# A change to a kernel

A Trainium2 kernel in Tile. Each change is traced through the code before it is run; then its result is given, and at the end why.

## The inputs

From the reference program:

~~~python
D_MODEL = 1024
BATCH = 1
SEQ = 2048
DEPTH = 1
N_MEM = 256
D_MIX = D_MODEL
RET_WIDTH = D_MIX // 2
RET_HEADS = 4
RET_HEAD_DIM = RET_WIDTH // RET_HEADS
POOL_WIDTH = D_MIX - RET_WIDTH
POOL_WINDOWS = (2, 4, 8, 16)
POOL_GROUP = POOL_WIDTH // len(POOL_WINDOWS)
IN_COLS = 4 * RET_WIDTH + POOL_WIDTH
CHUNK = 128
ROPE_BASE = 10000.0
XA_HEADS = 4
XA_HEAD_DIM = D_MODEL // XA_HEADS
D_FF = ((8 * D_MODEL // 3 + 255) // 256) * 256
CONV_WIDTH = 3
EPS = 1e-6
kernel_name = "hybrid_retention_pool_trunk"
_drawn_inputs = setup_inputs
def setup_inputs(seed: int = 0) -> dict:
    key = jax.random.key(seed)
    ks = jax.random.split(key, 24)
    def nrm(k, shape, scale):
        return jax.random.normal(k, shape, jnp.float32) * scale
    L = DEPTH
    x = nrm(ks[0], (BATCH, SEQ, D_MODEL), 1.0)
    mem = nrm(ks[1], (BATCH, N_MEM, D_MODEL), 1.0)
    offs = jax.random.randint(ks[2], (BATCH, 1), 0, 1024, dtype=jnp.int32)
    positions = (offs + jnp.arange(SEQ, dtype=jnp.int32)[None, :]).astype(jnp.int32)
    return {
        "x": x,
        "mem": mem,
        "positions": positions,
        "mix_norm_g": 1.0 + nrm(ks[3], (L, D_MODEL), 0.02),
        "w_in": nrm(ks[4], (L, D_MODEL, IN_COLS), D_MODEL ** -0.5),
        "ret_gn_g": 1.0 + nrm(ks[5], (L, RET_WIDTH), 0.02),
        "pool_w": nrm(ks[6], (L, len(POOL_WINDOWS), POOL_GROUP, POOL_GROUP), POOL_GROUP ** -0.5),
        "pool_scale": 0.5 + nrm(ks[7], (L, POOL_WIDTH), 0.1),
        "w_out": nrm(ks[8], (L, D_MIX, D_MODEL), (2.0 * D_MIX) ** -0.5),
        "xa_norm_g": 1.0 + nrm(ks[9], (L, D_MODEL), 0.02),
        "mem_norm_g": 1.0 + nrm(ks[10], (D_MODEL,), 0.02),
        "xa_wq": nrm(ks[11], (L, D_MODEL, D_MODEL), D_MODEL ** -0.5),
        "xa_wkv": nrm(ks[12], (L, D_MODEL, 2 * D_MODEL), D_MODEL ** -0.5),
        "xa_wo": nrm(ks[13], (L, D_MODEL, D_MODEL), (2.0 * D_MODEL) ** -0.5),
        "ffn_norm_g": 1.0 + nrm(ks[14], (L, D_MODEL), 0.02),
        "ffn_w_up": nrm(ks[15], (L, D_MODEL, 2 * D_FF), D_MODEL ** -0.5),
        "ffn_conv_w": nrm(ks[16], (L, CONV_WIDTH, 2 * D_FF), CONV_WIDTH ** -0.5),
        "ffn_conv_b": nrm(ks[17], (L, 2 * D_FF), 0.01),
        "ffn_w_down": nrm(ks[18], (L, D_FF, D_MODEL), (2.0 * D_FF) ** -0.5),
        "final_norm_g": 1.0 + nrm(ks[19], (D_MODEL,), 0.02),
    }
def setup_inputs(seed=0):
    import zlib
    import numpy as np
    out = dict(_drawn_inputs(seed))
    spreads = {}
    factors = {'mix_norm_g': 4.544,
     'ret_gn_g': 8.0,
     'xa_norm_g': 8.0,
     'mem_norm_g': 8.0,
     'ffn_norm_g': 15.086,
     'ffn_conv_b': 30.091,
     'final_norm_g': 8.057}
    for name, (base, spread) in spreads.items():
        noise = np.random.default_rng([zlib.crc32(name.encode()), seed]).standard_normal(out[name].shape)
        drawn = base * np.exp(spread * noise) if base else spread * noise
        out[name] = __import__('jax').numpy.asarray(drawn.astype(out[name].dtype))
    for name, factor in factors.items():
        out[name] = (out[name] * factor).astype(out[name].dtype)
    return out
~~~

## The kernel

This version passes the check below. Parts that the changes do not touch are left out, as marked.

~~~python
import math
from contextlib import ExitStack, nullcontext
import concourse.bass as bass
import concourse.tile as tile
from concourse import mybir
from concourse._compat import with_exitstack
F32 = mybir.dt.float32
F32R = mybir.dt.float32r
I32 = mybir.dt.int32
AF = mybir.ActivationFunctionType
ALU = mybir.AluOpType
AX = mybir.AxisListType
P = 128
D = 1024
KT = D // P
SEQ = 2048
NMEM = 256
T = 1024
SUB = 512
NB = SEQ // T
NS = T // SUB
HEADS = 4
DFF = 2816
NF = DFF // P
# ... lines 25 to 56 left out
    def take(self, n=1):
        best = self.oldest(n)
        assert best is not None, "no room"
        i = best[1]
        for j in range(n):
            del self.freed[i + j]
        return Region(self, i, n)
# ... lines 64 to 67 left out
        at = arena.base + first * w
# ... lines 69 to 81 left out
    def take(self, n=1):
        fits = [(a.oldest(n), at) for at, a in enumerate(self.arenas) if a.oldest(n) is not None]
        assert fits, "no room"
        return self.arenas[min(fits)[1]].take(n)
# ... lines 86 to 91 left out
    def take(self, most=99):
        i = next(i for i in self.freed if i < most)
        self.freed.remove(i)
        r = self.one[i].take()
        r.back = lambda: self.freed.append(i)
        return r
@with_exitstack
def trunk(ctx, tc, xT, memT, pos, w_qkgu, w_v, wkv, wqT, wo, wout_r, wout_p, poolT, w_up, w_dn, vecs, consts, outT):
    nc = tc.nc
    pe, act, dve, pool, sp = nc.tensor, nc.scalar, nc.vector, nc.gpsimd, nc.sync
    cp = ctx.enter_context(tc.tile_pool(name="cp", bufs=1))
# ... lines 103 to 110 left out
    X = G[:, : 2 * KT * T].rearrange("p (j t) -> p j t", t=T)
# ... lines 112 to 115 left out
    B = Joined(Arena(G, 16 * T, 12, T), new_e(F32R))
# ... lines 117 to 120 left out
    R = cp.tile([P, 3 * T], F32, tag="R", name="R")
    Q = cp.tile([P, 3 * T], F32R, tag="Q", name="Q")
    S = [new_s(F32, j) for j in range(2)]
    raws = Places([(R, j * T) for j in range(3)] + [(r, 0) for r in S], T)
    prs = Places([(Q, j * T) for j in range(3)], T)
    vc = cp.tile([P, vecs.shape[1]], F32, tag="vecs", name="vecs")
    cs_t = cp.tile([P, consts.shape[1]], F32, tag="consts", name="consts")
# ... lines 128 to 134 left out
    pscale, gng = vec(4), vec(4)
# ... lines 136 to 140 left out
    def cst(n):
        nonlocal o
        o += n
        return cs_t[:, o - n : o]
    ident, one = cst(P), cst(1)
    dmat = [cst(P) for _ in range(HEADS)]
    xi, xi2, zeta = cst(HEADS), cst(HEADS), cst(HEADS)
    invf, half_pi, icnt = cst(1), cst(1), cst(16)
    lg = [math.log1p(-(2.0 ** (-5 - h))) for h in range(HEADS)]
# ... lines 150 to 157 left out
    state = cp.tile([P, HEADS, P], F32, tag="state", name="state")
    halo = cp.tile([P, 2 * NF, 2], F32, tag="halo", name="halo")
# ... lines 160 to 181 left out
    def tt(eng, out, a, b, op):
        return eng.tensor_tensor(out=out, in0=a, in1=b, op=op)
# ... lines 184 to 189 left out
    def bcast(v, n):
        return v.rearrange("p (a o) -> p a o", o=1).to_broadcast([P, v.shape[1], n])
    def split(src, hi, lo, g=None, kept=False):
        if g is None:
            one = act.activation(hi, src, AF.Copy)
            two = tt(dve, lo, src, hi.bitcast(F32), ALU.subtract)
        else:
            one = act.activation(hi, src, AF.Identity, scale=g)
            two = stt(lo, src, g, hi.bitcast(F32), ALU.mult, ALU.subtract)
        if kept:
            tc.keep_in_program_order(one)
        if kept == "both":
            tc.keep_in_program_order(two)
    def passes(ps, lhs, rhs, start, stop, more=False):
        (lh, ll), (rh, rl) = lhs, rhs
        pe.matmul(ps, lh, rh, start=start, stop=False, skip_group_check=more)
        pe.matmul(ps, lh, rl, start=False, stop=False, skip_group_check=more)
        latest[0] = pe.matmul(ps, ll, rh, start=False, stop=stop, skip_group_check=more)
    def new_raw():
        r = raws.take()
        r.free()
        return r.f
    def new_pair():
        r = prs.take()
        r.free()
        return r.r.rearrange("p (i n) -> p i n", i=2)
    def pairs(raw):
        out = []
        for h in range(2):
            r = raw[h] if isinstance(raw, list) else raw[:, h * SUB : (h + 1) * SUB]
            pr = new_pair()
            split(r, pr[:, 0], pr[:, 1])
# ... lines 222 to 226 left out
        for _ in range(3):
# ... lines 228 to 234 left out
    turned, chained = [], []
    latest = [None]
    def finish():
        for _ in behind[0]:
            pass
    def unit(raw, rhs, evac, order=range(KT)):
        units([raw if isinstance(raw, list) else pairs(raw)], rhs, [evac], order, lambda k: k)
    def units(weights, rhs, evacs, order, at):
        ps = [[single() if NS * n + s == 5 else mmps() for s in range(NS)] for n, _ in enumerate(weights)]
# ... lines 244 to 257 left out
    def load_tile(src, room=None):
        raw = new_raw() if room is None else room.f
        fetched[0] = sp.dma_start(raw, src.rearrange("p k n -> p (k n)"))
        return raw
# ... lines 262 to 264 left out
        ps = aux()
# ... lines 266 to 273 left out
    def spread(y, outs, keep=True, late=False):
# ... lines 275 to 278 left out
        at = 0
        one_pair = prs.take() if late else None
        for out in outs:
# ... lines 282 to 284 left out
            for i, v in enumerate((yh.bitcast(F32), yl)):
                di = d.r[:, i * SUB : i * SUB + n * P]
                last = tt(dve, di.rearrange("p (a b) -> p a b", a=n), ident.rearrange("p (o b) -> p o b", o=1).to_broadcast([P, n, P]), bcast(v[:, at : at + n], P), ALU.mult)
# ... lines 288 to 292 left out
            act.activation(out, ps, AF.Copy)
            at += n
        return last
    def spread_steps(y, outs):
# ... lines 297 to 301 left out
        for s in range(len(outs)):
            ds.append(prs.take())
            for i, v in enumerate((yh.bitcast(F32), yl)):
                di = ds[s].r[:, i * SUB : (i + 1) * SUB]
                tt(dve, di.rearrange("p (a b) -> p a b", a=n), ident.rearrange("p (o b) -> p o b", o=1).to_broadcast([P, n, P]), bcast(v[:, s * n : (s + 1) * n], P), ALU.mult)
        for _ in range(4):
            yield
        for out, d in zip(outs, ds):
            ps = aux()
            with tc.issue_after(latest[0].ins):
# ... lines 312 to 314 left out
            act.activation(out, ps, AF.Copy)
    def squares(k, src, s_ap, eng=dve, kept=False, bank=False):
        if k == 0:
            one = act.activation(s_ap, src, AF.Square)
        elif bank:
            q = auxp.tile([P, SUB], F32, tag="aux", name=nm("aux"))
            one = act.activation(q, src, AF.Square)
            tt(eng, s_ap, s_ap, q, ALU.add)
        else:
            q = TT.take()
            m = src.shape[-1]
            one = act.activation(q.f[:, :m], src, AF.Square)
            tt(eng, s_ap, s_ap, q.f[:, :m], ALU.add)
            q.free()
        if kept:
            tc.keep_in_program_order(one)
    def folded_weights():
# ... lines 332 to 336 left out
        own = [prs.take() for _ in range(2)]
# ... lines 338 to 345 left out
        memory, first = [raws.take() for _ in range(2)], new_raw()
        for q in range(4):
            to = memory[q // 2].f[:, q % 2 * SUB : (q % 2 + 1) * SUB].rearrange("p (k m) -> p k m", m=NMEM)
            sp.dma_start(to, memT.rearrange("(k p) m -> p k m", p=P)[:, 2 * q : 2 * q + 2])
            if q < 2:
                sp.dma_start(first[:, q * SUB : (q + 1) * SUB], wkv[0][:, 4 * q : 4 * q + 4].rearrange("p k n -> p (k n)"))
        second = load_tile(wkv[1])
        tc.keep_in_program_order(act.activation(warm.f[:, P : 2 * P], warm.f[:, :P], AF.Identity))
        lead = mmps()
        for _ in range(9):
# ... lines 356 to 361 left out
        def wide_pair(raw, parts=1):
            u, w = wide(), T // parts
            for i in range(parts):
                split(raw[:, i * w : (i + 1) * w], *(r[:, i * w : (i + 1) * w] for r in u))
            return u
        def row_pair(src):
            raw = new_raw()
            sp.dma_start(raw, src)
            return wide_pair(raw)
        u0 = wide()
        for k in range(KT):
            h, j = divmod(k, 4)
            split(memory[h].f[:, j * NMEM : (j + 1) * NMEM], mh[:, k], ml[:, k], memg[:, k : k + 1], kept="both")
            if k in (0, 3):
                at = slice(k // 3 * SUB, (k // 3 + 1) * SUB)
                split(first[:, at], u0[0][:, at], u0[1][:, at], kept="both")
# ... lines 378 to 380 left out
        def memory_norm():
            for r in memory:
                tc.keep_in_program_order(act.activation(r.f, r.f, AF.Square))
# ... lines 384 to 399 left out
        def keys(n):
            project(n)
            if n == 1:
                sp.dma_start(cs_t, consts)
                memory_norm()
            if n % 2:
# ... lines 406 to 409 left out
                split(v, kp4[:, n - 1 : n + 1, 0], kp4[:, n - 1 : n + 1, 1])
# ... lines 411 to 413 left out
        def memory_values(n):
            project(KT + n)
            if n % 2:
                split(bank[0].rearrange("p (n m) -> p n m", n=2), vp4[:, n - 1 : n + 1, 0], vp4[:, n - 1 : n + 1, 1])
# ... lines 418 to 429 left out
        def score_weights(h):
            dp = [row_pair(wqT[(2 * h + dt) * P : (2 * h + dt + 1) * P, :]) for dt in range(2)]
            for k2 in range(KT // 2):
                ps = mmps()
                for j in range(2):
                    for dt in range(2):
                        k = 2 * k2 + j
                        passes(ps[:, j * NMEM : (j + 1) * NMEM], [r[:, k * P : (k + 1) * P] for r in dp[dt]],
                               (kp4[:, 2 * h + dt, 0], kp4[:, 2 * h + dt, 1]), dt == 0, dt == 1)
                t = result()
                for j in range(2):
                    k = 2 * k2 + j
                    act.activation(t.f[:, j * NMEM : (j + 1) * NMEM], ps[:, j * NMEM : (j + 1) * NMEM], AF.Identity, scale=xag[:, k : k + 1])
                keep(Md[h // 2, 2 * k2 : 2 * k2 + 2, :, (h % 2) * NMEM : (h % 2 + 1) * NMEM].rearrange("k p m -> p k m"), t, 2)
            if h == HEADS - 1:
                other_places((3, 4), [(G, kk.arena.base + (kk.first + i) * T) for i in (0, 2)])
        def output_weights(h):
            dp = [row_pair(wo[(2 * h + dt) * P : (2 * h + dt + 1) * P, :]) for dt in range(2)]
            for nh in range(2):
                for mt in range(2):
                    ps = mmps()
                    for dt in range(2):
                        lh = [vp4[:, 2 * h + dt, i, mt * P : (mt + 1) * P] for i in range(2)]
                        passes(ps, lh, [r[:, nh * SUB : (nh + 1) * SUB] for r in dp[dt]], dt == 0, dt == 1)
                    t = result()
                    act.activation(t.f, ps, AF.Identity, scale=rn[:, mt : mt + 1])
                    keep(tiles4(VWd, nh, 2 * h + mt), t, 4)
# ... lines 457 to 471 stand in the diff
                ps = mmps()
                lh = [pw.r[:, i * SUB + g * P : i * SUB + (g + 1) * P] for i in range(2)]
                passes(ps, lh, [r[:, nh * SUB : (nh + 1) * SUB] for r in u], True, True)
                t = result()
                act.activation(t.f, ps, AF.Copy)
                keep(tiles4(WPd, nh, g), t, 4)
            if g == 3:
                pw.free()
        def none_left():
            mp.free()
# ... lines 482 to 491 stand in the diff
        for s in range(NS):
            out.append(TT.take())
            fetched[0] = sp.dma_start(out[s].f[:, :SUB], xT[k * P : (k + 1) * P, b * T + s * SUB : b * T + (s + 1) * SUB])
        return out
    def load_x(k, s_acc, got):
        for s in range(NS):
            r = got[s].f[:, :SUB]
            split(r, *xpair(k, s), mixg[:, k : k + 1], kept=True)
            squares(k, r, s_acc[s].f[:, :SUB], kept=True)
            got[s].free()
    def load_x_wide(k, total):
        r = total if k == 0 else raws.take()
        f = r.f
        tc.keep_in_program_order(sp.dma_start(f, xT[k * P : (k + 1) * P, :T]))
        split(f, X[:, 2 * k], X[:, 2 * k + 1], mixg[:, k : k + 1], kept="both")
        tc.keep_in_program_order(act.activation(f, f, AF.Square))
        if k:
            tc.keep_in_program_order(tt(dve, total.f, total.f, f, ALU.add))
            r.free()
    def rope_tables(b):
        tau, r20, r8, inv_tau = _two_pi_parts()
        pt = TT.take()
        pi = pt.f[:, :SUB].bitcast(I32)
        for s in range(NS):
            at = b * T + s * SUB
            sp.dma_start(pi[64 * s : 64 * s + 64], pos[0:1, at : at + SUB].to_broadcast([64, SUB]))
# ... lines 518 to 520 left out
        def rnd(out, src, grid):
            m = 1.5 * 2.0 ** (23 + grid)
            ts(dve, out, src, m, ALU.add, -m, ALU.add)
# ... lines 524 to 537 left out
        def turns(out, src):
            m = 1.5 * 2.0**23
            ts(dve, out, src, inv_tau, ALU.mult, m, ALU.add)
# ... lines 541 to 560 left out
        act.activation(sm, n, AF.Sin, bias=half_pi, scale=-1.0)
        N_.free()
        yield S_, B2
    def stored_tables(b):
# ... lines 565 to 567 left out
        act.activation(minus.f[:, :SUB], got[1].f[:, :SUB], AF.Copy, scale=-1.0)
        for i, r in enumerate((*got, minus)):
            sp.dma_start(rope_d[i], r.f[:, :SUB])
            r.free()
    def value_weights(kp, where=None):
        raw = new_raw()
        sp.dma_start(raw.rearrange("p (k n) -> p k n", k=2), w_v[2 * kp : 2 * kp + 2].rearrange("k p n -> p k n"))
        u = (B if where is None else B.arenas[where]).take(2)
        for i in range(2):
            r = raw[:, i * SUB : (i + 1) * SUB]
            split(r, u.r[:, i * T : i * T + SUB], u.r[:, i * T + SUB : (i + 1) * T])
        return u
    def values(rn, wp, step, v):
        v4 = v.f.rearrange("p (h c d) -> p h c d", h=HEADS, c=KT)
        for t0 in range(0, KT, 2):
# ... lines 583 to 590 left out
            for t in (t0, t0 + 1):
                act.activation(v4[:, :, t], ps[t - t0].rearrange("p (h d) -> p h d", h=HEADS), AF.Identity, scale=rn()[:, t : t + 1])
# ... lines 593 to 595 left out
    def retention(b, h, qkg, v):
# ... lines 597 to 602 left out
        class Half:
# ... lines 604 to 607 left out
            def scores(self):
# ... lines 609 to 616 left out
                act.activation(self.kn.f[:, :SUB], kt, AF.Identity, scale=zeta[:, h : h + 1])
# ... lines 618 to 641 left out
            def scaled(self, rr):
                for c in range(4):
                    act.activation(col(self.kn.f, c), col(self.y, c), AF.Identity, scale=rr[:, 4 * self.s + c : 4 * self.s + c + 1])
# ... lines 645 to 654 left out
        with tc.issue_after(latest[0].ins) if h == HEADS - 1 else nullcontext():
# ... lines 656 to 669 left out
        chained.append(ts(dve, rr, rr, xi[:, h : h + 1], ALU.mult))
# ... lines 671 to 674 left out
        if h == HEADS - 1:
            yield
        c.mixed()
    def add_residual(b, n, s_acc, got=None, acc=None):
        def evac(s, ps):
# ... lines 680 to 682 left out
            if got is not None:
                split(d, *xpair(n, s))
# ... lines 685 to 689 left out
    def attention(sums, beside, pace):
        scl, nscl = (smp.tile([P, 8], F32, tag="scl", name=nm("scl"), bufs=2) for _ in range(2))
        low, high, far = B.arenas[0].take(KT), B.arenas[0].take(KT // 2), B.arenas[1].take(KT // 2)
        tables = [low, None, new_z(F32R).take(KT)]
        prob = [([high, far], [high.r, far.r]), ([low], [low.r[:, : 4 * T], low.r[:, 4 * T :]])]
        def load_m(hp):
            out = mw[hp]
            for kp in range(KT // 2):
                raw = new_raw()
                fetched[0] = sp.dma_start(raw.rearrange("p (k n) -> p k n", k=2), Md[hp, 2 * kp : 2 * kp + 2].rearrange("k p n -> p k n"))
                if hp == 0 and kp == 0:
                    out += [(pr[:, 0], pr[:, 1]) for pr in pairs(raw)]
                    yield
                    continue
                for i in range(2):
                    u = tables[2 * hp].r[:, (2 * kp + i) * T : (2 * kp + i + 1) * T]
                    split(raw[:, i * SUB : (i + 1) * SUB], u[:, :SUB], u[:, SUB:], kept=hp == 1)
                    out.append((u[:, :SUB], u[:, SUB:]))
                yield
        def turn(pt, t, e):
            tp = aux()
            for j in range(4):
                pe.transpose(tp[:, j * P : (j + 1) * P], e.f[:, j * P : (j + 1) * P], ident)
            hi, lo = (r.rearrange("p (k t) -> p k t", t=T)[:, :, t * P : (t + 1) * P] for r in pt[1])
            turned.append(act.activation(hi, tp.rearrange("p (k t) -> p k t", k=4), AF.Copy))
# ... lines 715 to 720 stand in the diff
        more_m = load_m(1)
        late = []
        for i in range(2 * KT):
            hp, t = divmod(i, KT)
            ps = mmps()
            for k in range(KT):
                x2 = [X[:, 2 * k + j, t * P : (t + 1) * P] for j in range(2)]
                passes(ps, x2, mw[hp][k], k == 0, k == KT - 1)
            if i == 0:
                rn, _, _ = norm_tables(sums, wide=False)
                ts(dve, scl, rn, 1.0 / 16.0, ALU.mult)
                ts(dve, nscl, rn, -1.0 / 16.0, ALU.mult)
            mx, sm = small(2), small(2)
            dve.reduce_max(out=mx, in_=ps.rearrange("p (h m) -> p h m", h=2), axis=AX.X)
            ts(dve, mx, mx, nscl[:, t : t + 1], ALU.mult)
            e = TT.take()
            for j in range(2):
                act.activation(e.f[:, j * NMEM : (j + 1) * NMEM], ps[:, j * NMEM : (j + 1) * NMEM], AF.Exp,
                               bias=mx[:, j : j + 1], scale=scl[:, t : t + 1], accum_out=sm[:, j : j + 1])
            dve.reciprocal(sm, sm)
            for j in range(2):
                ej = e.f[:, j * NMEM : (j + 1) * NMEM]
                ts(dve, ej, ej, sm[:, j : j + 1], ALU.mult)
            if len(late) == 2:
                turn(*late.pop(0))
# ... lines 746 to 759 left out
    def weight_sums():
# ... lines 761 to 763 left out
        for at, (k0, n) in enumerate(ROUNDS):
            jobs += [((w_dn[2 * j], w_dn[2 * j + 1]), k0, n, Dd[at, j]) for j in range(KT // 2)]
        def sums(w, k0, n, to):
            a11, a12, a21, a22 = (block(w, i // 2, i % 2, k0, n) for i in range(4))
            d = [to[i][:, : n * P] for i in range(4)]
# ... lines 769 to 779 left out
        live, jobs, at = [], [sums(*j) for j in jobs], 0
        others = len(jobs) - columns
        while jobs or live:
# ... lines 783 to 785 left out
            here, there = halo[:, at % 32], halo[:, 40]
            tc.keep_in_program_order(act.activation(here, cs_t[:, P : P + 2], AF.Copy))
            turn = pool.tensor_copy(there, here)
            with tc.issue_after(turn.ins):
# ... lines 790 to 792 left out
    class Round:
        def __init__(self, src, n, groups):
            self.src, self.n, self.groups = src, n, groups
    def right(i, j, h):
        at = (4 * i + j) * T + h * SUB
        return G[:, at : at + SUB]
    def low(x, hi, lo, how):
        if how == "copy":
            t = aux()[:, : x.shape[-1]]
            act.activation(t, x, AF.Copy)
            x = t
        tt(dve, lo, x, hi.bitcast(F32), ALU.subtract)
    def combining(rd, i, j, kept=False):
        r = TT.take()
        x = r.f[:, :SUB]
        sp.dma_start(x, rd.src(i, j))
# ... lines 809 to 811 left out
        one = act.activation(hi, x, AF.Copy, scale=-1.0 if i == 2 else 1.0)
        if kept:
            tc.keep_in_program_order(one)
# ... lines 815 to 827 left out
    def send(to, aps):
        for i, a in aps.items():
            sp.dma_start(to[i], a)
# ... lines 831 to 838 left out
    class Member:
        def __init__(self, w, sums, k0, halves):
            self.n = halves
            part = lambda g, h: block(w, g, h, k0, halves)
            own = [sums[i][:, : halves * P] for i in range(4)]
            self.loads = [part(0, 0), own[2], own[1], part(0, 1), own[0], own[3], part(1, 1)]
            self.raw = {}
        def fetch(self, i):
            r = raws.take()
            fetched[0] = sp.dma_start(r.f[:, : self.n * P], self.loads[i])
            self.raw[i] = r
        def high(self, i, pr):
            w = self.n * P
            p2 = pr.r.rearrange("p (i n) -> p i n", i=2)
            act.activation(p2[:, 0, :w], self.raw[i].f[:, :w], AF.Copy)
            return p2[:, 0, :w], p2[:, 1, :w]
        def low(self, i, hi, lo):
            low(self.raw[i].f[:, : self.n * P], hi, lo, self.how[i])
            self.raw.pop(i).free()
# ... lines 858 to 867 left out
    class Up(Member):
# ... lines 869 to 878 left out
        def evac(self, i, ps):
# ... lines 880 to 887 left out
            else:
                act.activation(d, ps, AF.Copy)
            if i > 4:
                pending.extend(self.conv(i - 5))
        def conv(self, g):
            f = self.f + g * NF
            src = self.val if g else self.gate
            a = src.f[:, EDGE - 2 :]
            def one():
                until_room(CC, 1)
                self.c[g] = CC.take()
                if self.b:
                    pool.tensor_copy(a[:, :2], halo[:, f])
                else:
                    pool.tensor_copy(halo[:, f], a[:, T:])
                act.activation(self.c[g].f, a[:, 2:], AF.Identity, bias=cb[:, f : f + 1], scale=cw[2][:, f : f + 1])
# ... lines 904 to 906 left out
            def three():
                c = self.c[g].f
                stt(c, a[:, :T], cw[0][:, f : f + 1], c)
                src.free()
            def four():
                act.activation(self.c[0].f, self.c[0].f, AF.Silu)
            def five():
# ... lines 914 to 918 left out
                to = Gd[self.b, at]
                def store():
                    send(to, {3: one, 5: two} if second else {0: one, 7: two})
# ... lines 922 to 925 left out
                def pair():
# ... lines 927 to 931 left out
                    sp.dma_start(b12, to[7])
                    sp.dma_start(b11, to[0])
                    todo = sums_of(b11, b12, one, two, t)
                    def keep():
                        send(to, {4: t, 1: b12, 2: b11, 6: one})
# ... lines 937 to 943 left out
    class Down(Member):
# ... lines 945 to 949 left out
        def residual(self, q):
# ... lines 951 to 953 left out
            sp.dma_start(t.f[:, :SUB], Xd[self.b, 2 * self.j + q // 2][:, s * SUB : (s + 1) * SUB])
# ... lines 955 to 959 left out
        def evac(self, i, ps):
# ... lines 961 to 969 left out
            elif self.at == 0 and i in (0, 1, 2, 6):
                act.activation(four[:, q], ps, AF.Copy, scale=-1.0 if q > 1 else 1.0)
# ... lines 972 to 987 left out
            def gain(q):
                n = 2 * self.j + q // 2
                act.activation(four[:, q], four[:, q], AF.Identity, scale=fing[:, n : n + 1])
            def out(q):
# ... lines 992 to 1002 left out
                if self.b + 1 < NB:
                    after(2, lambda: sp.dma_start(Yd[n][:, s * SUB : (s + 1) * SUB], v))
# ... lines 1005 to 1014 left out
            if closing:
# ... lines 1016 to 1021 left out
                total = sums[half(self.b, q)].f[:, :SUB]
                for t, g in squared[:2]:
                    g()
                    tt(dve, total, total, t.f[:, :SUB], ALU.add)
# ... lines 1026 to 1056 left out
    class Ending:
        def __init__(self, b, s):
            self.b, self.s = b, s
        def factors(self, rest=None, room=None):
# ... lines 1061 to 1071 left out
            act.activation(t, ps, AF.Sqrt, bias=eps, scale=1.0 / D)
# ... lines 1073 to 1082 left out
        def scaled(self, ns, parts=1):
            at = self.b * T + self.s * SUB
            for n in ns:
# ... lines 1086 to 1090 left out
                (act if self.s and n % 2 else sp).dma_start(outT[n * P : (n + 1) * P, at : at + SUB], v)
    def wide_norm(y, halves, rb):
# ... lines 1093 to 1097 left out
        for s in halves:
            d = prs.take()
            for i, v in enumerate((yh.bitcast(F32), yl)):
                di = d.r[:, i * SUB : (i + 1) * SUB]
                tt(dve, di.rearrange("p (a b) -> p a b", a=n), ident.rearrange("p (o b) -> p o b", o=1).to_broadcast([P, n, P]), bcast(v[:, s * n : (s + 1) * n], P), ALU.mult)
# ... lines 1103 to 1107 left out
            act.activation(rb[s].f[:, :SUB], ps, AF.Copy)
# ... lines 1109 to 1114 left out
        for _ in wide_norm(y, range(NS), rb):
            yield
    def last_norm(b, n, s, rb):
        t = TT.take()
        v = t.f[:, :SUB]
        def scale():
# ... lines 1121 to 1124 left out
        def store():
            sp.dma_start(outT[n * P : (n + 1) * P, b * T + s * SUB : b * T + (s + 1) * SUB], v)
            t.free()
        sp.dma_start(v, Yd[n][:, s * SUB : (s + 1) * SUB])
        after(2, scale)
# ... lines 1130 to 1139 left out
        for _ in range(99):
# ... lines 1141 to 1158 left out
    def run(rds):
# ... lines 1160 to 1184 left out
        def fill():
            lows()
            if len(made) < len(items) and prs.room():
                m, i = items[len(made)][2:]
                while i not in m.raw:
                    fetch()
                made.append(prs.take())
                highs.append((m, i, *m.high(i, made[-1])))
            while fetches and raws.room():
# ... lines 1194 to 1201 left out
        for at, (rd, g, m, i) in enumerate(items):
            clock[0] = at
            if at == len(items) - 24:
                dve.memset(eps, EPS)
                tc.keep_in_program_order(act.activation(phalo[:, 0, 1:2], eps, AF.Sqrt))
# ... lines 1207 to 1249 left out
        at = i * 2 * T + j * SUB
        return z.f[:, at : at + SUB]
    def quarter_sums(b, t1, t2, z):
        def load(j):
            out = []
            for k in (j, j + 4):
                out.append(new_raw())
                sp.dma_start(out[-1], xT[k * P : (k + 1) * P, b * T : (b + 1) * T])
# ... lines 1258 to 1260 left out
        for j in range(KT // 2):
            x11, x12, x21, x22 = ahead.pop(0)
            d3, d4 = part_of(z, 0, j), part_of(z, 1, j)
            g1, g2 = mixg[:, j : j + 1], mixg[:, j + 4 : j + 5]
            r = TT.take()
            t = r.f[:, :SUB]
            tc.keep_in_program_order(act.activation(t, x12, AF.Identity, scale=g1))
            tc.keep_in_program_order(tt(dve, x12, x11, x12, ALU.subtract))
            split(x12, *fourth(t1, j), g1)
            yield
            stt(d3, x22, g2, t, ALU.mult, ALU.subtract)
            stt(x11, x11, g1, d3, ALU.mult, ALU.add)
            negated(x11, *fourth(t2, j))
            yield
            stt(d4, x21, g2, x11, ALU.mult, ALU.subtract)
            r.free()
            if j + 2 < KT // 2:
                ahead.append(load(j + 2))
            yield
    def negated(src, hi, lo):
        act.activation(hi, src, AF.Copy, scale=-1.0)
        stt(lo, src, -1.0, hi.bitcast(F32), ALU.mult, ALU.subtract)
    def head_projections(b, v, rb, t1, t2, z, got):
        nonlocal raws, prs
        rooms = [(R, 0), (R, T), (R, 2 * T), None, (S[1], 0)]
        rooms = [(rooms[i][0], rooms[i][1] + h * SUB) for i in raws.freed for h in range(1 if i == 2 else 2) if i != 3]
        raws = Places(rooms, SUB)
        side = Arena(R, 5 * SUB, 1, SUB).take().f
# ... lines 1289 to 1294 stand in the diff
        def turned_sums():
            for j in range(KT // 2):
                split(part_of(z, 0, j), *fourth(t3, j))
                yield
            z.free(0, 2)
            yield from scaled_tables()
        def scaled_tables():
            out = Z.take(2)
            tables.append(out)
            for to, half in ((0, 0), (0, 1), (2, 0), (1, 1)):
                p, i = slice(64 * half, 64 * half + 64), min(to, 1)
                sp.dma_start(out.f[p, i * T : (i + 1) * T].rearrange("p (s c) -> p s c", s=NS), rope_d[to].rearrange("(s p) c -> p s c", s=NS))
            yield
            yield
            for j in range(KT // 2):
# ... lines 1310 to 1315 stand in the diff
                    tt(dve, d, d, rb[s].f[:, :SUB], ALU.mult)
                yield
        def operand(i, j):
            if i in (1, 2, 4):
                return fourth({1: t1, 2: t2, 4: t3}[i], j)
            return xpair(j + (4 if i in (3, 5) else 0), int(i in (5, 6)))
        def pool_steps(g, d):
            for s in range(NS):
                while TT.room() < (3 if g else 2):
                    yield
                u, *bufs = [TT.take() for _ in range(3 if g else 2)]
                own = d.f[:, s * SUB : (s + 1) * SUB]
                tt(dve, u.f[:, 16 : 16 + SUB], own, rb[s].f[:, :SUB], ALU.mult)
                dve.tensor_copy(u.f[:, 0:16], phalo[:, g])
                dve.tensor_copy(phalo[:, g], u.f[:, SUB : SUB + 16])
                src, lo = u, 1
                for i in range(g + 1):
                    if i % 2 == 0:
                        yield
                    sh = 1 << i
                    to = bufs[i % 2]
                    tt(dve, to.f[:, lo : 16 + SUB], src.f[:, lo : 16 + SUB], src.f[:, lo - sh : 16 + SUB - sh], ALU.add)
                    src = to
                    lo += 2 * sh
                cur, m = u.f[:, 16 : 16 + SUB], src.f[:, 16 : 16 + SUB]
                w = 2 << g
                if b == 0 and s == 0:
                    tt(dve, m[:, :w], m[:, :w], icnt[:, :w], ALU.mult)
                    ts(dve, m[:, w:], m[:, w:], 1.0 / w, ALU.mult)
                    tt(dve, own, m, cur, ALU.subtract)
                else:
                    stt(own, m, 1.0 / w, cur, ALU.mult, ALU.subtract)
# ... lines 1348 to 1351 left out
        class Heads(Member):
# ... lines 1353 to 1357 left out
                both_gates = all(n // 4 == 2 for n in self.groups)
                self.acc = []
                for n in self.groups:
                    if n // 4 == 2:
                        gates[n % 4] = None if both_gates else [TT.take() for _ in range(NS)]
                    if n // 4 == 2 and not both_gates:
                        self.acc.append([g.f[:, :SUB] for g in gates[n % 4]])
                    else:
                        r = place()
                        self.acc.append([r.f[:, q * SUB : (q + 1) * SUB] for q in range(NS)])
                        outs[n] = r
            def high(self, i, pr):
                hi, lo = pr.r[:, :SUB], pr.r[:, SUB:]
                one = act.activation(hi, self.raw[i].f, AF.Copy)
                if self is members[0]:
                    tc.keep_in_program_order(one)
                return hi, lo
            def evac(self, i, ps):
                role, q = ((0, 0), (1, 1), (0, 1), (0, 0), (1, 1), (0, 1), (1, 0))[i]
                d = self.acc[role][q]
                if (role, q) == (1, 0):
                    self.final(role, q, d, ps)
                elif (role, q) in self.seen:
                    tt(dve, d, d, ps, ALU.subtract if role else ALU.add)
# ... lines 1382 to 1388 stand in the diff
                        tt(dve, out, a, m, ALU.mult)
                    else:
                        dve.scalar_tensor_tensor(out=out, in0=a, scalar=-1.0, in1=m, op0=ALU.mult, op1=ALU.mult)
                n = self.groups[role]
                kind, h = divmod(n, 4)
                if kind < 2:
# ... lines 1395 to 1401 stand in the diff
                elif kind == 2:
                    if gates[h] is None:
                        gates[h] = [None] * NS
                    if gates[h][q] is None:
                        gates[h][q] = TT.take()
                    g = gates[h][q].f[:, :SUB]
                    times(g, src, rb[q].f[:, :SUB])
                    act.activation(g, g, AF.Silu)
                    if n in outs and all(gates[h]):
                        outs.pop(n).free()
                else:
                    if src is not d:
                        act.activation(d, src, AF.Copy, scale=-1.0)
                    self.ended.append(n)
                    if self.ended.count(n) == NS:
                        todo.append(pool_steps(h, outs[n]))
        class Late:
            def __init__(self, n, h):
                r, p = wout_r[n], WPd[n]
                self.parts = ((0, r[:, 2:3]), (1, p[:, 0:2]), (3, r[:, 3:4])) if h else ((0, p[:, 2:4]), (2, r[:, 0:2]))
                self.raw, self.ahead = {}, not h
            def fetch(self, i):
                r = raws.take()
                for at, w in self.parts:
                    fetched[0] = sp.dma_start(r.f.rearrange("p (k c) -> p k c", c=P)[:, at : at + w.shape[1]], w)
                self.raw[i] = r
            def high(self, i, pr):
                hi, lo = pr.r[:, :SUB], pr.r[:, SUB:]
                one = act.activation(hi, self.raw[i].f, AF.Copy)
                if self.ahead:
                    tc.keep_in_program_order(one)
                return hi, lo
            def low(self, i, hi, lo):
                low(self.raw[i].f, hi, lo, "")
                self.raw.pop(i).free()
        def settle(last=False):
            ready.sort(key=lambda r: r[1].arena is not far)
            first = [r for r in ready if r[0] not in (3, 5)]
            if first and pieces.oldest(2):
                k, d = first[0]
                u = pieces.take(2)
                to = [u.r[:, :T], u.r[:, T:]]
            elif last and ready:
                k, d = ready[0]
                if k == 3:
                    u, to = None, [X[:, 2 * KT - 2], X[:, 2 * KT - 1]]
                else:
                    assert far.room() == 4
                    B.arenas[1] = new_e(F32R)
                    u = B.arenas[1].take(2)
                    to = [u.r[:, :T], u.r[:, T:]]
            else:
                return
            ready.remove((k, d))
            for s in range(NS):
                split(d.f[:, s * SUB : (s + 1) * SUB], *(r[:, s * SUB : (s + 1) * SUB] for r in to))
            d.free()
            mix[k] = (u, to)
# ... lines 1460 to 1464 left out
        own = len(items)
# ... lines 1466 to 1470 left out
        def fill():
# ... lines 1472 to 1474 left out
            if len(made) < len(items) and prs.room():
                m, i = items[len(made)]
                while i not in m.raw:
                    fetch()
                made.append(prs.take())
                highs.append((m, i, *m.high(i, made[-1])))
            while fetches and raws.room():
                fetch()
        def step():
            if todo and next(todo[0], True) is not None:
                todo.pop(0)
        while True:
            yield
            if got:
                break
            fill()
        pieces, far = B.arenas[0], new_e(F32)
        t3 = pieces.take(4)
        todo.append(turned_sums())
        for at, (m, i) in enumerate(items[:own]):
            while len(made) <= at or highs:
                fill()
            if m.acc is None:
                m.begun()
            ps = gathered(m, i, False)
            pr = made[at].r.rearrange("p (i n) -> p i n", i=2)
            for j in range(KT // 2):
# ... lines 1502 to 1507 stand in the diff
                    step()
            next(behind[0], None)
            with tc.issue_after(chained[-1].ins) if m is members[-1] and len(chained) == HEADS else nullcontext():
                step()
                step()
            next(under[0], None)
# ... lines 1514 to 1527 stand in the diff
        while ready:
            settle(True)
        assert all(u is not None for u in mix) and far.room() == 4
        got.append(mix)
        for at in range(own, len(items)):
            while len(made) <= at or highs:
                fill()
            yield made[at].r.rearrange("p (i n) -> p i n", i=2)
            made[at].free()
            fill()
        S[0] = new_s(F32, 0)
        raws = Places([(R, j * T) for j in range(3)] + [(r, 0) for r in S], T)
        prs = Places([(Q, j * T) for j in range(3)], T)
    def rows_norm(s_acc):
        rn = smp.tile([P, 8], F32, tag="rn", name=nm("rn"), bufs=3)
        dve.tensor_copy(rn, stats([r.f[:, : r.f.shape[1] // SUB * SUB] for r in s_acc]))
        for r in s_acc:
            r.free()
        return rn
    def norm_tables(s_acc, wide=True, late=False):
        rn = rows_norm(s_acc)
        rb, last = [], None
        if wide:
            rb = [TT.take() for _ in range(NS)]
            last = spread(rn, [r.f[:, :SUB] for r in rb], late=late)
        return rn, rb, last
    def normed_tiles(b, j, q, rb, kept=False):
        for i, v in enumerate(q):
            n, s = j + 4 * (i // 2), i % 2
            one = stt(v, v, ffng[:, n : n + 1], rb[s].f[:, :SUB], ALU.mult, ALU.mult)
            if kept:
                tc.keep_in_program_order(one)
# ... lines 1560 to 1573 left out
    def fetch_tiles(b, j):
        x = [TT.take() for _ in range(4)]
        for i, r in enumerate(x):
            sp.dma_start(r.f[:, :SUB], Xd[b, j + 4 * (i // 2)][:, i % 2 * SUB : (i % 2 + 1) * SUB])
        return x
    def first_tiles(own):
        rb = [TT.take() for _ in range(NS)]
        spread(own[0], [r.f[:, :SUB] for r in rb], late=True)
        yield
        for j in range(KT // 2):
            x = fetch_tiles(0, j)
            yield
            yield from normed_tiles(0, j, [r.f[:, :SUB] for r in x], rb, True)
            for r in x:
                r.free()
    def later_tiles(b, j, rb):
        x = fetch_tiles(b, j)
        steps = normed_tiles(b, j, [r.f[:, :SUB] for r in x], rb)
        def step():
            if next(steps, True) is None:
                after(2, step)
            else:
                for r in x:
                    r.free()
        after(2, step)
# ... lines 1599 to 1609 stand in the diff
        if n in (24, 25):
            wv.append(value_weights(len(wv), 1))
        if n > 23:
            next(under[0], None)
    rb = [TT.take() for _ in range(NS)]
    normed, tables0 = (rn, rb), stored_tables(0)
    behind[0] = spread_steps(rn, [r.f[:, :SUB] for r in rb])
    raws = Places([(R, j * T) for j in range(3)] + [(r, 0) for r in S], T)
    slow[0], paced[0], spacing[0] = False, True, 1
    for b in range(NB):
        t1, t2 = (B.arenas[0].take(4) for _ in range(2))
        v, z = Z.take(4), Z.take(4)
        more_sums = quarter_sums(b, t1, t2, z)
        next(more_sums)
        got, place = [], [0]
        heads = head_projections(b, v, normed[1], t1, t2, z, got)
        def between():
            next(behind[0], None)
            if b == 0:
                next(under[0], None)
                for _ in range(2):
                    next(tables0, None)
            place[0] += 1
            for _ in range(2 if place[0] > 2 else 1):
                next(more_sums, None)
# ... lines 1635 to 1640 left out
        values(lambda: normed[0], wv, between, v)
# ... lines 1642 to 1664 left out
        for n in range(first, KT):
            raw = new_raw()
            sp.dma_start(raw[:, :SUB], wout_r[n].rearrange("p k c -> p (k c)"))
            fetched[0] = sp.dma_start(raw[:, SUB:], WPd[n].rearrange("p k c -> p (k c)"))
            got, ahead = ahead, fetch_x(b, n + 1) if n + 1 < KT else None
            unit(raw, mixed, add_residual(b, n, xs, got=got))
        for u, _ in mix:
            if u is not None:
                u.free()
        beside = stored_tables(b + 1) if b + 1 < NB else first_tiles(own)
# ... lines 1675 to 1677 left out
        for _ in beside:
# ... lines 1679 to 1688 left out
        def opening(room, wv):
# ... lines 1690 to 1692 left out
            for kp in range(KT // 2):
                with tc.issue_after(fetched[0].ins):
                    wv.append(value_weights(kp))
                if kp:
                    yield
        def fetch_acc(n):
            acc.append(Z.take())
            sp.dma_start(acc[n].f, Xd[b, n])
        fetch_acc(0)
        for n in range(KT):
# ... lines 1703 to 1707 left out
            with tc.issue_after(turned[10].ins) if n < 2 else nullcontext():
                weights = pairs(load_tile(VWd[n]))
            if n == KT - 1 and b + 1 < NB:
                finish()
                wv = []
                behind[0] = opening(prob[0][0], wv)
# ... lines 1714 to 1728 left out
        if b + 1 < NB:
            normed, own = [None, [], None], []
            for u in acc:
                u.free()
            def norms(xs, nxt, normed, own):
                yield
                with tc.issue_after(latest[0].ins):
# ... lines 1736 to 1740 left out
                with tc.issue_after(latest[0].ins):
                    own.append(rows_norm(xs))
                yield
            behind[0] = norms(xs, nxt, normed, own)
    for _ in under[0]:
        pass
    both[0] = False
    raws = Places([(R, j * SUB) for j in range(6)] + [(r, j * SUB) for r in S for j in range(2)], SUB)
    prs = Places([(Q, j * T) for j in range(3)] + [(B.arenas[1].t, j * T) for j in range(4)], T)
# ... lines 1750 to 1764 left out
    for a in (state.rearrange("p h n -> p (h n)"), cs_t[:, P + 1 : P + 1 + SUB]):
# ... lines 1766 to 1779 left out
_INS = ["xT", "memT", "pos", "w_qkgu", "w_v", "wkv", "wqT", "wo", "wout_r", "wout_p", "poolT", "w_up", "w_dn", "vecs", "consts"]
def _constants():
    import numpy as np
    lg = np.log1p(-(2.0 ** (-5 - np.arange(HEADS)))).astype(np.float32).astype(np.float64)
# ... lines 1784 to 1787 left out
    for h in range(HEADS):
# ... lines 1789 to 1800 left out
def _layout(inputs):
# ... lines 1802 to 1809 left out
    r = HEADS * P
    per = [cols(a[n].reshape(-1)) for n in ("mix_norm_g", "xa_norm_g", "mem_norm_g", "ffn_norm_g", "final_norm_g", "pool_scale", "ret_gn_g")]
    per += [cols(a["ffn_conv_w"][0, j]) for j in range(3)] + [cols(a["ffn_conv_b"][0])]
    got = {
# ... lines 1814 to 1823 left out
        "poolT": a["pool_w"][0].transpose(0, 2, 1),
# ... lines 1825 to 1842 left out
~~~

## The check

Each version is built for the chip and then run in the instruction-level simulator with its race detector on. The run must end, and the outputs must be finite and agree with the reference within bounds. A version can fail by a data race, a semaphore race, a deadlock, NaN or inf, wrong values, a read of memory that it has not written, or a refusal by the build. The simulator fills memory that was never written with NaN and refuses most reads of bytes that still belong to an earlier tile. Tile gives a tile its slot at its first write; tiles of one tag take their slots in the order in which the code first writes them, while other ready work may be reordered; a deadlock over slots is found when the kernel is built.

## Change 1, to the kernel above

~~~diff
--- before.py
+++ after.py
@@ -457,15 +457,15 @@
             if h == HEADS - 1:
                 vv.free()
         pool_pair = []
+        def pool_factors():
+            raw = new_raw()
+            r3 = raw[:, :SUB].rearrange("p (g c) -> p g c", g=4)
+            sp.dma_start(r3, poolT.rearrange("g p c -> p g c"))
+            pw = prs.take()
+            tt(dve, r3, r3, bcast(pscale, P), ALU.mult)
+            split(raw[:, :SUB], pw.r[:, :SUB], pw.r[:, SUB:])
+            pool_pair.append(pw)
         def pool_weights(g):
-            if g == 0:
-                raw = new_raw()
-                r3 = raw[:, :SUB].rearrange("p (g c) -> p g c", g=4)
-                sp.dma_start(r3, poolT.rearrange("g p c -> p g c"))
-                pw = prs.take()
-                tt(dve, r3, r3, bcast(pscale, P), ALU.mult)
-                split(raw[:, :SUB], pw.r[:, :SUB], pw.r[:, SUB:])
-                pool_pair.append(pw)
             pw = pool_pair[0]
             u = row_pair(wout_p[g])
             for nh in range(2):
@@ -482,10 +482,12 @@
             for r in own:
                 r.free()
         K, V, M, O, W = keys, memory_values, score_weights, output_weights, pool_weights
-        for f, *a in ((K, 0), (K, 1), (K, 2), (K, 3), (K, 4), (K, 5), (K, 6), (M, 0), (K, 7), (V, 0), (M, 1), (V, 1), (V, 2), (M, 2),
-                      (V, 3), (V, 4), (O, 0), (M, 3), (V, 5), (O, 1), (V, 6), (V, 7), (O, 2), (W, 0), (W, 1), (O, 3), (W, 2), (W, 3),
+        for f, *a in ((K, 0), (K, 1), (K, 2), (K, 3), (K, 4), (K, 5), (K, 6), (K, 7), (V, 0), (M, 0), (V, 1), (M, 1), (V, 2), (V, 3),
+                      (M, 2), (O, 0), (V, 4), (M, 3), (V, 5), (V, 6), (O, 1), (V, 7), (O, 2), (W, 0), (W, 1), (O, 3), (W, 2), (W, 3),
                       (none_left,)):
             f(*a)
+            if f is M and a[0] == 3:
+                pool_factors()
             yield
     def fetch_x(b, k):
         out = []
@@ -715,6 +717,7 @@
             tt(dve, lo, tp.rearrange("p (k t) -> p k t", k=4), hi.bitcast(F32), ALU.subtract)
             e.free()
         turned.clear()
+        tc.keep_in_program_order(act.activation(halo[:, 39], cs_t[:, P : P + 2], AF.Exp))
         mw = [[], []]
         for _ in load_m(0):
             pass
@@ -1289,6 +1292,7 @@
         prs.freed.append(len(prs.one))
         prs.one.append(Arena(new_s(F32R, 0), 0, 1, T))
         chained.clear()
+        read = [None]
         todo, ready, mix, gates, outs, tables = [], [], [None] * KT, {}, {}, []
         def place():
             return Z.take() if Z.room() else far.take()
@@ -1310,6 +1314,9 @@
                 negated(part_of(z, 1, j), *xpair(j, 1))
                 yield
             z.free(2, 2)
+            if b == 0:
+                for _ in range(4):
+                    yield
             for i in range(2):
                 for s in range(NS):
                     d = out.f[:, i * T + s * SUB : i * T + (s + 1) * SUB]
@@ -1382,7 +1389,7 @@
                     self.final(role, q, d, d)
                 else:
                     self.seen.add((role, q))
-                    act.activation(d, ps, AF.Copy, scale=-1.0 if role else 1.0)
+                    read[0] = act.activation(d, ps, AF.Copy, scale=-1.0 if role else 1.0)
             def final(self, role, q, d, src):
                 def times(out, a, m):
                     if src is d:
@@ -1395,7 +1402,7 @@
                     cs, cols = tables[0], slice(q * SUB, (q + 1) * SUB)
                     c, sn = cs.f[:, cols], cs.f[:, T + q * SUB : T + (q + 1) * SUB]
                     for to, at in ((slice(0, 64), slice(64, 128)), (slice(64, 128), slice(0, 64))):
-                        act.activation(side[to], src[at], AF.Copy, scale=1.0 if src is d else -1.0)
+                        read[0] = act.activation(side[to], src[at], AF.Copy, scale=1.0 if src is d else -1.0)
                     tt(dve, side, side, sn, ALU.mult)
                     times(d, src, c)
                     tt(dve, d, d, side, ALU.add)
@@ -1502,6 +1509,9 @@
                 passes(ps, [pr[:, h, j * P : (j + 1) * P] for h in range(2)], operand(i, j), j == 0 and i in (0, 1, 3), j == KT // 2 - 1, i != 3)
             made[at].free()
             m.evac(i, ps)
+            with tc.issue_after(read[0].ins):
+                if at > own - 6:
+                    settle()
             fill()
             if at == own - 3:
                 for _ in range(5):
@@ -1514,14 +1524,12 @@
             if m is members[-1]:
                 if i in (1, 2, 4):
                     (t1, t2, t3)[(1, 2, 4).index(i)].free()
-                with tc.issue_after(chained[-1].ins) if len(chained) == HEADS else nullcontext():
-                    if at >= own - 6:
-                        settle()
             if at % 7 == 6 and m.groups[0] < 4:
                 finish()
                 behind[0] = kept(m.groups[0])
                 if m is members[-2]:
                     tables.pop().free()
+        settle()
         finish()
         while todo:
             step()
@@ -1599,11 +1607,11 @@
     under[0], spacing[0] = weight_sums(), 2
     raws = Places([(R, j * T) for j in range(3)] + [(r, 0) for r in S] + [(Z.t, j * T) for j in range(5)], T)
     results = Places([(Z.t, 5 * T + j * SUB) for j in range(6)], SUB)
-    wv, total, x_at = [], raws.take(), (2, 4, 6, 8, 10, 12, 18, 19)
+    wv, total, x_at = [], raws.take(), (5, 7, 8, 10, 12, 13, 18, 19)
     for n, _ in enumerate(folded_weights()):
         if n in x_at:
             load_x_wide(x_at.index(n), total)
-        if n == 21:
+        if n == 22:
             rn = rows_norm([total])
         if n in (22, 23):
             wv.append(value_weights(len(wv), 0))
~~~

### Trace

1. The hunks in order.
- Pool weights: the `poolT` load, the multiply by `pscale` and the split into `pw` leave `pool_weights(0)` for `pool_factors()`. This touches a raw room, one `prs` room and `cs_t`-free vector data.
- Job list: new order of K, V, M, O; `pool_factors()` is called after `(M, 3)`.
- Attention: a kept ACT `Exp` writes `halo[:, 39]` from `cs_t[:, P : P + 2]`.
- Heads: `read = [None]`, set by two ACT evacuations.
- `scaled_tables`: four more yields when `b == 0`.
- `settle()`: called right after `m.evac` for `at > own - 6`, under `issue_after(read[0].ins)`, and once after the loop; the old call behind the frees of t1, t2, t3 is gone.
- Opening: `x_at` moves later, and `rows_norm([total])` goes from n 21 to n 22.

2. Job list, by index. New: K0..K7 at 0..7, V0 8, M0 9, V1 10, M1 11, V2 12, V3 13, M2 14, O0 15, V4 16, M3 17, V5 18, V6 19, O1 20, V7 21, O2 22, W0 23, W1 24, O3 25, W2 26, W3 27, `none_left` 28. The old list also has 29 entries with M3 at 17. Does each consumer follow its producer? `score_weights(h)` reads `kp4[:, 2h + dt]`, written when an odd K n splits `n-1:n+1`. M0 needs K1, M1 K3, M2 K5, M3 K7: all earlier. `output_weights(h)` reads `vp4[:, 2h + dt]`: O0 needs V1 (10 before 15), O1 V3 (13 before 20), O2 V5 (18 before 22), O3 V7 (21 before 25). Every read has its writer.

3. Can the half-filled `bank` be overrun? It stays open between an even and an odd n while other jobs call `mmps()`. M uses four banks (`k2` 0..3) and O uses four (`nh` by `mt`). New gaps: V0-M0-V1, V4-M3-V5, V6-O1-V7, each four calls. The old list had V4, O0, M3, V5, eight calls with a bank open. The new spans are shorter than one the same pool already carried.

4. X rooms. `load_x_wide(k)` writes `X[:, 2k]` and `X[:, 2k + 1]`. Old times 2, 4, 6, 8, 10, 12, 18, 19; new 5, 7, 8, 10, 12, 13, 18, 19. Could wide weight rooms still lie there? `other_places((3, 4), ...)` runs at M3, index 17, in both, and k = 6 and 7 load at 18 and 19, after it. No other load comes earlier than before. Each holds its raw only within the call, and `total` is taken before the loop. After n = 19 the sum is complete, so `rows_norm([total])` at 22 reads it whole, and `rn` is first read at `spread_steps(rn, ...)` after the loop.

5. `pool_factors`. `raw` is taken with `new_raw()`, loaded, multiplied, split, all in one call, so no other taker intervenes. `pw` now stays from index 17 to 27 instead of 23 to 27. `own` holds two of the `prs` rooms; does any job in 18..22 need another? O jobs use `row_pair`, whose pairs come from `wide()`, and O3 at 25 already ran with `pw` held. `load_x_wide` takes raws only, and `value_weights` takes `B` and a raw. V5 to V7 go through `project` and `rows_norm` goes through `stats`; both bodies are left out. `stats` gets F32 accumulators and its visible line is `ps = aux()`. This remains an unseen point: if either took a `prs` room there would be an assertion. `pool_pair[0]` is filled at 17 and read at 23. The ordering of the writes and reads of Q room data is by tile access.

6. The new `Exp`. `halo` is [P, 44, 2], so `halo[:, 39]` is [P, 2], equal to the [P, 2] source. `cs_t` is loaded in `keys(1)`, so it is written. Who reads `halo[:, 39]`? `weight_sums` uses `at % 32` and 40. Conv with b = 0 writes `halo[:, f]` before conv with b = 1 reads it, and `run` follows every attention. The result is thrown away. All operands are legal for ScalarE, and the kept chain only points forward. It closes as a table warm-up.

7. `read[0]` when first used. The `with` is entered at `at = 0`, so `read[0]` must be set. `seen` is empty for the first evac; its role pair is (0, 0) if i = 0, which is neither (1, 0) nor seen, so the `else` sets it. The item list itself is in left-out lines, but accumulation starts `i in (0, 1, 3)`, and `t3` is only split by later steps, which fits i = 0 first. The name is a closure of `head_projections`, the scope that holds class `Heads`. The edge is NoSync from later ACT work onto an earlier ACT instruction, so no cycle.

8. The four yields. Each of the early items does two `step()` calls after its evac. Calls 1..4 split t3; call 5 takes `out`, appends `tables` and loads it; 6 is empty; 7..10 run `negated`; old call 11 scales i = 0 and call 12 scales i = 1. New: call 11 frees `z` (2, 2) and stops, 12, 13, 14 stop, 15 scales i = 0, 16 scales i = 1. Calls 15 and 16 follow item 7. Is an unscaled table read before? A q/k `final` occurs at i = 3, 4, 5, 6 of a member. If member 0 were q/k, the passing code would multiply by unscaled tables at item 3, since its scaling followed item 5. So member 0 is not one, and member 1 has its first final at item 10. Item 7 comes before 10, three items spare.

9. Does the delay disturb rooms or operands? `z.free(2, 2)` and `Z.take(2)` keep their calls. t3 is ready at call 4 (after item 1), read at i = 4. `xpair(j, 1)` is written at calls 7..10, after items 3 and 4, read at i = 6. Neither moves. Pool steps queue behind by four calls out of more than a hundred, and `while todo: step()` drains the rest.

10. `settle` timing. Last member: items own-7..own-1. Old calls: own-6..own-1, six. New: own-5..own-1 plus one after the loop, six. Rooms: t1, t2 and t3 are freed after i = 1, 2 and 4 of the last member, and each then gives two pairs to the settles that follow its free. Is any t overwritten before its matmuls? A room is taken only after the free, which follows the `passes` reading it. G overlaps are ordered by the access tracking, so the dropped `chained` edge was ordering for speed only.

11. End of settling. `while ready: settle(True)` takes the pieces path first for k outside (3, 5). Twelve slots serve six such k. k = 3 goes to X rooms `2 * KT - 2` and `2 * KT - 1`, only after all heads have used them. For k = 5, `assert far.room() == 4` needs far emptied; the sort puts far entries first, and they go into pieces before it. Six settles happen in both versions, so far drains equally unless a ready entry arrives late; those fall in the final loop.

12. Weighing. Nothing printed gives a fault. The riskiest new access is the table scaling moved to calls 15 and 16, closed by `step()` twice per item against a first q/k final at item 10. What stays open is `prs` room inside `project` and `stats` while `pw` is held longer. The forecast is a pass.

Verdict before the run: it passes the check (chance of passing: 77 in 100).

### Result

The version passed the check.

## Why change 1 passed

A near version read memory that it had not written, or went out of bounds:

~~~text
RuntimeError: Attempt to read data for sbuf tensor halo_94 (id: 17) accessed memory that's uninitialized
~~~

From that version to this one:

~~~diff
--- before.py
+++ after.py
@@ -718,5 +718,5 @@
             e.free()
         turned.clear()
-        tc.keep_in_program_order(act.activation(halo[:, 39], halo[:, 38], AF.Exp))
+        tc.keep_in_program_order(act.activation(halo[:, 39], cs_t[:, P : P + 2], AF.Exp))
         mw = [[], []]
         for _ in load_m(0):
~~~

The new ACT instruction in `attention` throws its result away, but it still reads a real operand. `halo[:, 39]` is only its output. Its source `cs_t[:, P : P + 2]` takes in the `one` column and the first column of `dmat`. `sp.dma_start(cs_t, consts)` in `keys(1)` fills the whole tile while `folded_weights` runs, long before any attention.

The near version differs in that operand alone: it read `halo[:, 38]`. `halo` is [P, 44, 2]. `weight_sums` writes `halo[:, at % 32]`, so at most column 31, and `halo[:, 40]`. Conv writes `halo[:, f]` only when `run` comes, after the first attention. No printed line writes column 38 before that read, and the simulator refused it: `halo_94 ... accessed memory that's uninitialized`. The deciding rule comes from the message and the check's statement: the F32 source of an activation needs bytes already written, even when the value is never used.

The output column needs no earlier writer, and conv at `b` 0 writes its columns before conv at `b` 1 reads them, so the leftover value never reaches the result.

On a chip. No chip run of this version is shown, and a pass in the simulator leaves that open.

The trace in hindsight. The forecast was right. Step 6 decided it: the source is `cs_t`, loaded in `keys(1)`, and the value is thrown away. It did not spell out that a `halo` source would have lacked a writer, though its list of column users (`at % 32` and 40) holds what is needed.

One detail of step 5 is false: `prs` is a `Places`, whose `take` calls `next(...)` over `freed` and has no assertion, so a missing `prs` room would end the build with an exception from `next`, not with the "no room" assertion of `Arena` and `Joined`. The verdict does not rest on it.

Step 5 left `prs` room inside `project` and `stats` open; the clean build and run settle that for this version. Steps 7, 8 and 11 leaned on the left-out item list, member groups and ready entries, with step 8 also inferring from the earlier pass.

To carry over. When a change adds a dummy activation only for its side effect, find the write that fills its source bytes before the first run of that line; a column of a persistent tile that other code writes only later does not serve.
